# Start-up of the trunk kernel: the RMS statistics of the two input streams are reduced to per-token inverse roots before the first modulation products, so the two-bank PSUM pool can be shared

A Trainium2 kernel in Tile, reviewed for correctness before it was run.

## The reference

~~~python
import math
import jax, jax.numpy as jnp
from jax import lax
import numpy as np
D_MODEL = 1024
BATCH = 1
SEQ = 256
DEPTH = 2
GRID_W = 64
CTX_LEN = 256
N_MOD = 9
D_FF = int(math.ceil(8 * D_MODEL / 3 / 128)) * 128
FFN_RES = 0.5
ROPE_BASE = 10000.0
EPS = 1e-6
NEG_INF = -1e30
A_WIDTH = D_MODEL // 4
A_HEADS = 4
A_HEAD_DIM = A_WIDTH // A_HEADS
CHUNK = 128
B_WIDTH = D_MODEL // 2
B_HEADS = 4
B_V_DIM = B_WIDTH // B_HEADS
B_QK_DIM = B_V_DIM // 2
C_WIDTH = D_MODEL // 4
C_HEAD_DIM = 64
C_HEADS = C_WIDTH // C_HEAD_DIM
C_KV_HEADS = 2
C_GROUP = C_HEADS // C_KV_HEADS
WINDOW = 128
BLK = 128
D_MIX = A_WIDTH + B_WIDTH + C_WIDTH
W_UV_A = 2 * A_WIDTH
W_Q_B = B_HEADS * 2 * B_QK_DIM
W_Q_C = C_HEADS * C_HEAD_DIM
W_K_B = B_HEADS * 2 * B_QK_DIM
W_V_B = B_HEADS * B_V_DIM
W_K_C = C_KV_HEADS * C_HEAD_DIM
W_V_C = C_KV_HEADS * C_HEAD_DIM
IN_COLS = W_UV_A + W_Q_B + W_Q_C + W_K_B + W_V_B + W_K_C + W_V_C
KV_START = W_UV_A + W_Q_B + W_Q_C
SPLITS = (W_UV_A, W_UV_A + W_Q_B, KV_START, KV_START + W_K_B, KV_START + W_K_B + W_V_B,
          KV_START + W_K_B + W_V_B + W_K_C)
KV_SPLITS = (W_K_B, W_K_B + W_V_B, W_K_B + W_V_B + W_K_C)
kernel_name = 'hybrid_diffusion_trunk'
def rmsnorm(x, g):
    xf = x.astype(jnp.float32)
    y = xf * lax.rsqrt(jnp.mean(xf * xf, axis=-1, keepdims=True) + EPS)
    return (y * g.astype(jnp.float32)).astype(x.dtype)
def axial_rope_tables(rows, dim):
    row = jnp.repeat(jnp.arange(rows, dtype=jnp.float32), GRID_W)
    col = jnp.tile(jnp.arange(GRID_W, dtype=jnp.float32), rows)
    quarter = dim // 4
    inv = ROPE_BASE ** (-jnp.arange(quarter, dtype=jnp.float32) / quarter)
    ar = row[:, None] * inv[None, :]
    ac = col[:, None] * inv[None, :]
    ang = jnp.concatenate([ar, ar, ac, ac], axis=-1)
    return jnp.cos(ang), jnp.sin(ang)
def apply_rope(x, cos, sin):
    shape = (x.shape[1],) + (1,) * (x.ndim - 3) + (x.shape[-1],)
    cos = cos.reshape(shape).astype(x.dtype)
    sin = sin.reshape(shape).astype(x.dtype)
    x1, x2, x3, x4 = jnp.split(x, 4, axis=-1)
    rot = jnp.concatenate([-x2, x1, -x4, x3], axis=-1)
    return x * cos + rot * sin
def adaln_in(s, g_pre, shift, scale):
    return rmsnorm(s, g_pre) * (1 + scale) + shift
def adaln_out(s, y, g_post, gate, weight):
    return s + weight * gate * rmsnorm(y, g_post)
def swiglu(y, wg, wu, wd):
    return (jax.nn.silu(y @ wg) * (y @ wu)) @ wd
def ffn_sublayer(s, mod, j, g_pre, g_post, wg, wu, wd):
    y = adaln_in(s, g_pre, mod[..., 3 * j, :, :], mod[..., 3 * j + 1, :, :])
    return adaln_out(s, swiglu(y, wg, wu, wd), g_post, mod[..., 3 * j + 2, :, :], FFN_RES)
def chunk_gmlp(uv, v_gain, w_s, b_s):
    b_, l_, _ = uv.shape
    u, v = jnp.split(jax.nn.gelu(uv), 2, axis=-1)
    v = rmsnorm(v.reshape(b_, l_, A_HEADS, A_HEAD_DIM), v_gain)
    v = v.reshape(b_, l_ // CHUNK, CHUNK, A_HEADS, A_HEAD_DIM)
    mixed = jnp.einsum('hpq,bnqhc->bnphc', w_s, v) + b_s.T[:, :, None]
    return u * mixed.reshape(b_, l_, A_WIDTH)
def diff_softmax(q, k, v, lam):
    s = jnp.einsum('bqhmd,bkhmd->bhmqk', q, k).astype(jnp.float32) * (B_QK_DIM ** -0.5)
    p = jax.nn.softmax(s, axis=-1)
    w = p[:, :, 0] - lam * p[:, :, 1]
    return jnp.einsum('bhqk,bkhe->bqhe', w.astype(v.dtype), v)
def diff_attention_latent(q, k_all, v_all, lam):
    b_, l_ = q.shape[:2]
    nb = l_ // BLK
    qb = jnp.moveaxis(q.reshape((b_, nb, BLK) + q.shape[2:]), 1, 0)
    ob = lax.map(lambda qi: diff_softmax(qi, k_all, v_all, lam), qb)
    return jnp.moveaxis(ob, 0, 1).reshape((b_, l_) + ob.shape[3:])
def diff_post(o, g_sub, lam_init):
    return (rmsnorm(o, g_sub) * (1 - lam_init)).reshape(o.shape[0], o.shape[1], -1)
def swa_latent(q, k, v, kc, vc, sink):
    b_, l_ = q.shape[:2]
    nb = l_ // BLK
    qb = q.reshape(b_, nb, BLK, C_KV_HEADS, C_GROUP, C_HEAD_DIM)
    pad = ((0, 0), (1, 1), (0, 0), (0, 0), (0, 0))
    kp = jnp.pad(k.reshape(b_, nb, BLK, C_KV_HEADS, C_HEAD_DIM), pad)
    vp = jnp.pad(v.reshape(b_, nb, BLK, C_KV_HEADS, C_HEAD_DIM), pad)
    kband = jnp.concatenate([kp[:, :-2], kp[:, 1:-1], kp[:, 2:]], axis=2)
    vband = jnp.concatenate([vp[:, :-2], vp[:, 1:-1], vp[:, 2:]], axis=2)
    scale = C_HEAD_DIM ** -0.5
    s_band = jnp.einsum('bnqkgd,bnjkd->bnkgqj', qb, kband).astype(jnp.float32) * scale
    blk = jnp.arange(nb)
    qpos = blk[:, None] * BLK + jnp.arange(BLK)[None, :]
    kpos = (blk[:, None] - 1) * BLK + jnp.arange(3 * BLK)[None, :]
    valid = ((jnp.abs(qpos[:, :, None] - kpos[:, None, :]) <= WINDOW)
             & (kpos[:, None, :] >= 0) & (kpos[:, None, :] < l_))
    s_band = jnp.where(valid[None, :, None, None], s_band, NEG_INF)
    s_ctx = jnp.einsum('bnqkgd,bckd->bnkgqc', qb, kc).astype(jnp.float32) * scale
    s_sink = jnp.broadcast_to(sink.astype(jnp.float32)[None, None, :, :, None, None],
                              s_band.shape[:-1] + (1,))
    p = jax.nn.softmax(jnp.concatenate([s_band, s_ctx, s_sink], axis=-1), axis=-1)
    p_band = p[..., :3 * BLK].astype(v.dtype)
    p_ctx = p[..., 3 * BLK:-1].astype(v.dtype)
    out = (jnp.einsum('bnkgqj,bnjkd->bnqkgd', p_band, vband)
           + jnp.einsum('bnkgqc,bckd->bnqkgd', p_ctx, vc))
    return out.reshape(b_, l_, C_WIDTH)
def swa_context(q, kc, vc, sink):
    b_, l_ = q.shape[:2]
    s = jnp.einsum('bqkgd,bckd->bkgqc', q, kc).astype(jnp.float32) * (C_HEAD_DIM ** -0.5)
    s_sink = jnp.broadcast_to(sink.astype(jnp.float32)[None, :, :, None, None], s.shape[:-1] + (1,))
    p = jax.nn.softmax(jnp.concatenate([s, s_sink], axis=-1), axis=-1)[..., :-1]
    out = jnp.einsum('bkgqc,bckd->bqkgd', p.astype(vc.dtype), vc)
    return out.reshape(b_, l_, C_WIDTH)
def setup_inputs(seed: int = 0) -> dict:
    key = jax.random.key(seed)
    ks = jax.random.split(key, 19)
    f32 = jnp.float32
    nrm = lambda k, shape, s: jax.random.normal(k, shape, f32) * s
    return {
        'x': nrm(ks[0], (BATCH, SEQ, D_MODEL), 1.0),
        'c': nrm(ks[1], (BATCH, D_MODEL), 1.0),
        'ctx': nrm(ks[2], (BATCH, CTX_LEN, D_MODEL), 1.0),
        'c_ctx': nrm(ks[3], (D_MODEL,), 1.0),
        'w_mod': nrm(ks[4], (DEPTH, D_MODEL, N_MOD * D_MODEL), 0.5 * D_MODEL ** -0.5),
        'b_mod': nrm(ks[5], (DEPTH, N_MOD * D_MODEL), 0.01),
        'norm_pre': 1.0 + nrm(ks[6], (DEPTH, 3, D_MODEL), 0.02),
        'norm_post': 1.0 + nrm(ks[7], (DEPTH, 3, D_MODEL), 0.02),
        'ffn_w_gate': nrm(ks[8], (DEPTH, 2, D_MODEL, D_FF), D_MODEL ** -0.5),
        'ffn_w_up': nrm(ks[9], (DEPTH, 2, D_MODEL, D_FF), D_MODEL ** -0.5),
        'ffn_w_down': nrm(ks[10], (DEPTH, 2, D_FF, D_MODEL), D_FF ** -0.5),
        'w_in': nrm(ks[11], (DEPTH, D_MODEL, IN_COLS), D_MODEL ** -0.5),
        'w_out': nrm(ks[12], (DEPTH, D_MIX, D_MODEL), D_MIX ** -0.5),
        'gmlp_v_gain': 1.0 + nrm(ks[13], (DEPTH, A_HEADS, A_HEAD_DIM), 0.02),
        'gmlp_w_s': nrm(ks[14], (DEPTH, A_HEADS, CHUNK, CHUNK), CHUNK ** -0.5),
        'gmlp_b_s': nrm(ks[15], (DEPTH, A_HEADS, CHUNK), 0.02),
        'diff_lambda': nrm(ks[16], (DEPTH, 4, B_QK_DIM), 0.1),
        'diff_subln': 1.0 + nrm(ks[17], (DEPTH, B_V_DIM), 0.02),
        'swa_sink': nrm(ks[18], (DEPTH, C_HEADS), 0.5),
    }
def reference(x, c, ctx, c_ctx, w_mod, b_mod, norm_pre, norm_post, ffn_w_gate, ffn_w_up, ffn_w_down,
              w_in, w_out, gmlp_v_gain, gmlp_w_s, gmlp_b_s, diff_lambda, diff_subln, swa_sink):
    b_, l_, _ = x.shape
    c_len = ctx.shape[1]
    ROWS = l_ // GRID_W
    cos_b, sin_b = axial_rope_tables(ROWS, B_QK_DIM)
    cos_c, sin_c = axial_rope_tables(ROWS, C_HEAD_DIM)
    sc = jax.nn.silu(c)
    scc = jax.nn.silu(c_ctx)
    h = ctx
    for l in range(DEPTH):
        last = l == DEPTH - 1
        mod_x = (sc @ w_mod[l] + b_mod[l]).reshape(b_, N_MOD, 1, D_MODEL)
        mod_h = (scc @ w_mod[l] + b_mod[l]).reshape(N_MOD, 1, D_MODEL)
        lam_init = 0.8 - 0.6 * math.exp(-0.3 * l)
        lam_p = diff_lambda[l].astype(jnp.float32)
        lam = (jnp.exp(jnp.sum(lam_p[0] * lam_p[1])) - jnp.exp(jnp.sum(lam_p[2] * lam_p[3])) + lam_init)
        sink = swa_sink[l].reshape(C_KV_HEADS, C_GROUP)
        f0 = (norm_pre[l, 0], norm_post[l, 0], ffn_w_gate[l, 0], ffn_w_up[l, 0], ffn_w_down[l, 0])
        x = ffn_sublayer(x, mod_x, 0, *f0)
        h = ffn_sublayer(h, mod_h, 0, *f0)
        ax = adaln_in(x, norm_pre[l, 1], mod_x[:, 3], mod_x[:, 4])
        ah = adaln_in(h, norm_pre[l, 1], mod_h[3], mod_h[4])
        uv_x, qb_x, qc_x, kb_x, vb_x, kc_x, vc_x = jnp.split(ax @ w_in[l], SPLITS, axis=-1)
        if last:
            kb_h, vb_h, kc_h, vc_h = jnp.split(ah @ w_in[l][:, KV_START:], KV_SPLITS, axis=-1)
        else:
            uv_h, qb_h, qc_h, kb_h, vb_h, kc_h, vc_h = jnp.split(ah @ w_in[l], SPLITS, axis=-1)
        kb_h = kb_h.reshape(b_, c_len, B_HEADS, 2, B_QK_DIM)
        vb_h = vb_h.reshape(b_, c_len, B_HEADS, B_V_DIM)
        kc_h = kc_h.reshape(b_, c_len, C_KV_HEADS, C_HEAD_DIM)
        vc_h = vc_h.reshape(b_, c_len, C_KV_HEADS, C_HEAD_DIM)
        qb_x = apply_rope(qb_x.reshape(b_, l_, B_HEADS, 2, B_QK_DIM), cos_b, sin_b)
        kb_x = apply_rope(kb_x.reshape(b_, l_, B_HEADS, 2, B_QK_DIM), cos_b, sin_b)
        vb_x = vb_x.reshape(b_, l_, B_HEADS, B_V_DIM)
        qc_x = apply_rope(qc_x.reshape(b_, l_, C_KV_HEADS, C_GROUP, C_HEAD_DIM), cos_c, sin_c)
        kc_x = apply_rope(kc_x.reshape(b_, l_, C_KV_HEADS, C_HEAD_DIM), cos_c, sin_c)
        vc_x = vc_x.reshape(b_, l_, C_KV_HEADS, C_HEAD_DIM)
        o_a = chunk_gmlp(uv_x, gmlp_v_gain[l], gmlp_w_s[l], gmlp_b_s[l])
        k_all = jnp.concatenate([kb_h, kb_x], axis=1)
        v_all = jnp.concatenate([vb_h, vb_x], axis=1)
        o_b = diff_post(diff_attention_latent(qb_x, k_all, v_all, lam), diff_subln[l], lam_init)
        o_c = swa_latent(qc_x, kc_x, vc_x, kc_h, vc_h, sink)
        mix_x = jnp.concatenate([o_a, o_b, o_c], axis=-1) @ w_out[l]
        x = adaln_out(x, mix_x, norm_post[l, 1], mod_x[:, 5], 1.0)
        if not last:
            qb_h = qb_h.reshape(b_, c_len, B_HEADS, 2, B_QK_DIM)
            qc_h = qc_h.reshape(b_, c_len, C_KV_HEADS, C_GROUP, C_HEAD_DIM)
            oh_a = chunk_gmlp(uv_h, gmlp_v_gain[l], gmlp_w_s[l], gmlp_b_s[l])
            oh_b = diff_post(diff_softmax(qb_h, kb_h, vb_h, lam), diff_subln[l], lam_init)
            oh_c = swa_context(qc_h, kc_h, vc_h, sink)
            mix_h = jnp.concatenate([oh_a, oh_b, oh_c], axis=-1) @ w_out[l]
            h = adaln_out(h, mix_h, norm_post[l, 1], mod_h[5], 1.0)
        f1 = (norm_pre[l, 2], norm_post[l, 2], ffn_w_gate[l, 1], ffn_w_up[l, 1], ffn_w_down[l, 1])
        x = ffn_sublayer(x, mod_x, 2, *f1)
        if not last:
            h = ffn_sublayer(h, mod_h, 2, *f1)
    return x
_drawn_inputs = setup_inputs
def setup_inputs(seed=0):
    import zlib
    import numpy as np
    out = dict(_drawn_inputs(seed))
    spreads = {}
    factors = {'norm_pre': 4.333,
     'norm_post': 5.449,
     'gmlp_v_gain': 8.0,
     'gmlp_b_s': 8.0,
     'diff_subln': 41.712,
     'swa_sink': 8.0}
    for name, (base, spread) in spreads.items():
        noise = np.random.default_rng([zlib.crc32(name.encode()), seed]).standard_normal(out[name].shape)
        drawn = base * np.exp(spread * noise) if base else spread * noise
        out[name] = __import__('jax').numpy.asarray(drawn.astype(out[name].dtype))
    for name, factor in factors.items():
        out[name] = (out[name] * factor).astype(out[name].dtype)
    return out
~~~

## The kernel before

This version deadlocked:

~~~text
DeadlockException: Deadlock detected!
Tile pc34_238 (needed by I-239, InstMatmult from kernel.py::189) is waiting for a slot of tag 'c' of pool 'psc' (bufs=2); all of that tag's slots are held by pc6_136, pc7_137.
Tile stg51_332 (needed by I-333, InstDMACopy from kernel.py::129) is waiting for a slot of tag 'stg' of pool 'wst' (bufs=3); all of that tag's slots are held by stg32_234, stg38_266, stg50_330.
Tile gn956_6566 (needed by I-6567, InstDMACopy from kernel.py::476) is waiting for a slot of tag 'gn' of pool 'wk' (bufs=1); all of that tag's slots are held by gn73_451.
Tile bs957_6568 (needed by I-6569, InstDMACopy from kernel.py::479) is waiting for a slot of tag 'bs' of pool 'wk' (bufs=1); all of that tag's slots are held by bs74_453.
If the tiles on a line above must be live at the same time, raise bufs= for their tag or give some of them another tag.
  line 792, in kernel: with tile.TileContext(nc) as tc:
~~~

~~~python
import math
from contextlib import ExitStack
import numpy as np
import concourse.bass as bass
import concourse.tile as tile
from concourse import mybir
from concourse.masks import make_identity
from concourse._compat import with_exitstack
F32 = mybir.dt.float32
F32R = mybir.dt.float32r
AF = mybir.ActivationFunctionType
ALU = mybir.AluOpType
AX = mybir.AxisListType
PSUM = bass.MemoryType.PSUM
P = 128
D = 1024
SEQ = 256
CTX = 256
NT = SEQ + CTX
DEPTH = 2
KB = D // P
DFF = 2816
GRID_W = 64
EPS = 1e-6
NEG_INF = -1e30
QSCALE = 0.125
GELU_C = math.sqrt(2.0 / math.pi)
ROPE_BASE = 10000.0
U0, GV0, QB0, QC0, KB0, VB0, KC0, VC0 = 0, 256, 512, 1024, 1280, 1792, 2304, 2432
PHASES = ((0, 8), (8, 8), (16, 6))
XS = (0, SEQ)
HS = (SEQ, NT)
def rope_tables():
    rows = SEQ // GRID_W
    row = np.repeat(np.arange(rows, dtype=np.float32), GRID_W)
    col = np.tile(np.arange(GRID_W, dtype=np.float32), rows)
    quarter = 16
    inv = np.float32(ROPE_BASE) ** (-np.arange(quarter, dtype=np.float32) / np.float32(quarter))
    ar = row[:, None] * inv[None, :]
    ac = col[:, None] * inv[None, :]
    ang = np.concatenate([ar, ar, ac, ac], axis=-1).astype(np.float32)
    sign = np.repeat(np.array([-1, 1, -1, 1], np.float32), quarter)
    cos = np.cos(ang).T
    sin = (np.sin(ang) * sign[None, :]).T
    t = np.stack([np.concatenate([cos, cos], 0), np.concatenate([sin, sin], 0)], axis=1)
    return np.ascontiguousarray(t.astype(np.float32))
@with_exitstack
def trunk(ctx: ExitStack, tc: tile.TileContext, x, c, cx, c_ctx, w_mod, b_mod, norm_pre, norm_post,
          w_gate, w_up, w_down, w_in, w_out, v_gain, w_s, b_s, diff_lambda, diff_subln, swa_sink,
          rope, out):
    nc = tc.nc
    const = ctx.enter_context(tc.tile_pool(name="const", bufs=1))
    big = ctx.enter_context(tc.tile_pool(name="big", bufs=1))
    wst = ctx.enter_context(tc.tile_pool(name="wst", bufs=3))
    wsp = ctx.enter_context(tc.tile_pool(name="wsp", bufs=3))
    wk = ctx.enter_context(tc.tile_pool(name="wk", bufs=2))
    sm = ctx.enter_context(tc.tile_pool(name="sm", bufs=4))
    psa = ctx.enter_context(tc.tile_pool(name="psa", bufs=4, space=PSUM))
    psb = ctx.enter_context(tc.tile_pool(name="psb", bufs=2, space=PSUM))
    psc = ctx.enter_context(tc.tile_pool(name="psc", bufs=2, space=PSUM))
    cnt = [0]
    def nm(s):
        cnt[0] += 1
        return f"{s}{cnt[0]}"
    def pa():
        return psa.tile([P, 512], F32, tag="a", name=nm("pa"))
    def pb():
        return psb.tile([P, 512], F32, tag="b", name=nm("pb"))
    def pc():
        return psc.tile([P, 512], F32, tag="c", name=nm("pc"))
    def f32(ap):
        return ap.bitcast(F32)
    def split_lo(lo, full, hi):
        nc.vector.tensor_tensor(lo, full, f32(hi), op=ALU.subtract)
    ident = const.tile([P, P], F32, name="ident")
    make_identity(nc, ident)
    ones = const.tile([P, P], F32, name="ones")
    nc.vector.memset(ones, 1.0)
    negh = const.tile([P, 8], F32, name="negh")
    nc.vector.memset(negh, -0.5)
    sel = const.tile([P, 2], F32, name="sel")
    nc.vector.tensor_reduce(sel, ident.rearrange("p (j r) -> p r j", r=32)[:, 0:2, :],
                            axis=AX.X, op=ALU.add)
    sel1 = const.tile([P, 1], F32, name="sel1")
    nc.vector.tensor_copy(sel1, sel[:, 0:1])
    mask = const.tile([P, 2, P], F32, name="mask")
    nc.gpsimd.memset(mask, 0.0)
    nc.gpsimd.affine_select(mask[:, 0, :], mask[:, 0, :], pattern=[[-1, P]], compare_op=ALU.is_ge,
                            fill=NEG_INF, base=0, channel_multiplier=1)
    nc.gpsimd.affine_select(mask[:, 1, :], mask[:, 1, :], pattern=[[1, P]], compare_op=ALU.is_ge,
                            fill=NEG_INF, base=0, channel_multiplier=-1)
    S = big.tile([P, KB, NT], F32, name="S")
    Yh = big.tile([P, KB, NT], F32R, name="Yh")
    Yl = big.tile([P, KB, NT], F32R, name="Yl")
    coef = const.tile([P, DEPTH, 9, KB, 2], F32, name="coef")
    rows = wk.tile([P, P], F32, tag="of", name="rows")
    nc.sync.dma_start(rows[0:8, :], c[0].rearrange("(r p) -> r p", p=P))
    nc.sync.dma_start(rows[8:16, :], c_ctx.rearrange("(r p) -> r p", p=P))
    nc.sync.dma_start(rows[16:64, :], norm_pre.rearrange("l j (r p) -> (l j r) p", p=P))
    nc.sync.dma_start(rows[64:112, :], norm_post.rearrange("l j (r p) -> (l j r) p", p=P))
    nc.sync.dma_start(rows[112:114, :], diff_subln)
    par = const.tile([P, 114], F32, name="par")
    pt = pc()
    nc.tensor.transpose(pt[:, 0:114], rows[0:114, :], ident[0:114, 0:114])
    nc.vector.tensor_copy(par, pt[:, 0:114])
    npre = par[:, 16:64].rearrange("p (l j b) -> p l j b", l=DEPTH, j=3)
    npost = par[:, 64:112].rearrange("p (l j b) -> p l j b", l=DEPTH, j=3)
    sT = const.tile([P, KB, 32], F32, name="sT")
    nc.gpsimd.memset(sT, 0.0)
    th = sm.tile([P, 16], F32, tag="th", name="th")
    nc.scalar.activation(th, par[:, 0:16], AF.Tanh, scale=0.5)
    si = sm.tile([P, 16], F32, tag="th", name="si")
    nc.vector.scalar_tensor_tensor(si, th, 1.0, par[:, 0:16], op0=ALU.add, op1=ALU.mult)
    nc.vector.tensor_scalar(sT[:, :, 0:2], si.rearrange("p (s k) -> p k s", s=2), 0.5, None,
                            op0=ALU.mult)
    bm = const.tile([P, DEPTH, 72], F32, name="bm")
    def load_bm(l):
        r = wk.tile([P, P], F32, tag="of", name=nm("bmr"))
        nc.sync.dma_start(r[0:72, :], b_mod[l].rearrange("(r p) -> r p", p=P))
        t = pc()
        nc.tensor.transpose(t[:, 0:72], r[0:72, :], ident[0:72, 0:72])
        nc.vector.tensor_copy(bm[:, l, :], t[:, 0:72])
    load_bm(0)
    def stage(src_list, nk, ncol, slot="stg"):
        pool = wst if slot == "stg" else wsp
        st = pool.tile([P, 2048], F32, tag=slot, name=nm(slot))
        v = st[:, 0:nk * ncol].rearrange("p (k c) -> p k c", k=nk)
        for c0, c1, src in src_list:
            nc.sync.dma_start(v[:, :, c0:c1], src.rearrange("(k p) c -> p k c", p=P))
        return v
    def wchunk(src_list, nk, ncol, pair=False, into=None):
        v = stage(src_list, nk, ncol)
        if into is not None:
            hi, lo = into
        else:
            hi = wsp.tile([P, 2048], F32R, tag="hi", name=nm("hi"))[:, 0:nk * ncol].rearrange(
                "p (k c) -> p k c", k=nk)
            lo = wsp.tile([P, 2048], F32R, tag="lo", name=nm("lo"))[:, 0:nk * ncol].rearrange(
                "p (k c) -> p k c", k=nk)
        if pair:
            v4 = v.rearrange("p k (v g d) -> p k v g d", v=2, g=2)
            for g in range(2):
                hv = hi[:, :, g * P:(g + 1) * P].rearrange("p k (v d) -> p k v d", v=2)
                lv = lo[:, :, g * P:(g + 1) * P].rearrange("p k (v d) -> p k v d", v=2)
                nc.scalar.activation(hv, v4[:, :, :, g, :], AF.Copy)
                split_lo(lv, v4[:, :, :, g, :], hv)
            return hi, lo
        cut = [0, nk // 4, nk // 2, nk // 2 + nk // 4, nk] if nk >= 8 else [0, nk // 2, nk]
        for a, b in zip(cut, cut[1:]):
            nc.scalar.activation(hi[:, a:b, :], v[:, a:b, :], AF.Copy)
            split_lo(lo[:, a:b, :], v[:, a:b, :], hi[:, a:b, :])
        return hi, lo
    def acc3(o, terms):
        n = 3 * len(terms)
        i = 0
        for ah, al, bh, bl in terms:
            for r in (bh, bl):
                nc.tensor.matmul(o, lhsT=ah, rhs=r, start=(i == 0), stop=(i == n - 1))
                i += 1
        for ah, al, bh, bl in terms:
            nc.tensor.matmul(o, lhsT=al, rhs=bh, start=(i == 0), stop=(i == n - 1))
            i += 1
    def acc3_multi(groups):
        nk = len(groups[0][1])
        for k in range(nk):
            for o, terms, first in groups:
                ah, _, bh, bl = terms[k]
                nc.tensor.matmul(o, lhsT=ah, rhs=bh, start=(first and k == 0), stop=False,
                                 skip_group_check=True)
                nc.tensor.matmul(o, lhsT=ah, rhs=bl, start=False, stop=False,
                                 skip_group_check=True)
        for o, terms, first in groups:
            for k in range(nk):
                _, al, bh, _ = terms[k]
                nc.tensor.matmul(o, lhsT=al, rhs=bh, start=False, stop=(k == nk - 1),
                                 skip_group_check=True)
    def yterms(w, f0, s, src=None):
        hi, lo = w
        ah, al = src if src is not None else (Yh, Yl)
        return [(hi[:, k, f0:f0 + P], lo[:, k, f0:f0 + P], ah[:, k, s[0]:s[1]], al[:, k, s[0]:s[1]])
                for k in range(hi.shape[1])]
    def mod_pair(l, qb, slots=("stg", "stg")):
        v = [stage([(0, 256, w_mod[l, :, (q * KB + b) * P:(q * KB + b + 2) * P])], KB, 256, sl)
             for (q, b), sl in zip(qb, slots)]
        t = pc()
        for i in range(4):
            for j in range(4):
                k = 4 * (j % 2) + i
                nc.tensor.matmul(t[32 * j:32 * j + 32, 0:256], lhsT=sT[:, k, :],
                                 rhs=v[j // 2][:, k, :], start=(i == 0), stop=(i == 3),
                                 tile_position=(0, 32 * j))
        ev = wk.tile([P, 256], F32, tag="t256", name=nm("modev"))
        nc.scalar.activation(ev, t[:, 0:256], AF.Copy)
        u = pc()
        tmp = sm.tile([P, 2, 2, 2], F32, tag="modt", name=nm("modt"))
        for i in range(2):
            nc.tensor.transpose(u[:, i * P:(i + 1) * P], ev[:, i * P:(i + 1) * P], ident)
        for i in range(2):
            nc.vector.tensor_reduce(
                tmp[:, :, i, :],
                u[:, i * P:(i + 1) * P].rearrange("p (c j r) -> p c r j", c=2, j=2)[:, :, 0:2, :],
                axis=AX.X, op=ALU.add)
        def bc(ap):
            return ap.unsqueeze(2).to_broadcast([P, 2, 2])
        for n, (q, b) in enumerate(qb):
            dst = coef[:, l, q, b:b + 2, :]
            tn = tmp[:, n, :, :]
            j, kind = q // 3, q % 3
            bias = bc(bm[:, l, q * KB + b:q * KB + b + 2])
            if kind == 0:
                nc.vector.tensor_tensor(dst, tn, bias, op=ALU.add)
                continue
            nc.vector.tensor_tensor(tn, tn, bias, op=ALU.add)
            if kind == 1:
                nc.vector.scalar_tensor_tensor(dst, tn, 1.0, bc(npre[:, l, j, b:b + 2]),
                                               op0=ALU.add, op1=ALU.mult)
            else:
                nc.vector.scalar_tensor_tensor(dst, tn, 1.0 if j == 1 else 0.5,
                                               bc(npost[:, l, j, b:b + 2]), op0=ALU.mult,
                                               op1=ALU.mult)
    def mod_pairs(j):
        return ([[(3 * j, b), (3 * j + 1, b)] for b in range(0, KB, 2)]
                + [[(3 * j + 2, b), (3 * j + 2, b + 2)] for b in range(0, KB, 4)])
    modq = []
    def step(n=1):
        for _ in range(n):
            if modq:
                f = modq.pop(0)
                f()
    class Stat:
        def __init__(self, s):
            self.s = s
            self.nb = (s[1] - s[0]) // P
            self.ps = pc()
            self.n = 0
            self.sq = []
        def add(self, src):
            w = self.s[1] - self.s[0]
            sq = wk.tile([P, 256], F32, tag="sq", name=nm("sq"), bufs=5)[:, 0:w]
            nc.scalar.activation(sq, src, AF.Square)
            self.sq.append(sq)
            self.n += 1
            if self.n % 4 == 0:
                for j in range(4):
                    nc.tensor.matmul(self.ps[32 * j:32 * j + 32, 0:w], lhsT=ones[:, 0:32],
                                     rhs=self.sq[j], start=(self.n == 4), stop=(self.n == KB),
                                     tile_position=(0, 32 * j))
                self.sq = []
        def rms(self, eps):
            nb = self.nb
            row = wk.tile([P, 256], F32, tag="t256", name=nm("row"))
            nc.scalar.activation(row[:, 0:nb * P], self.ps[:, 0:nb * P], AF.Copy)
            tot = pc()
            for b in range(nb):
                nc.tensor.matmul(tot[:, b:b + 1], lhsT=row[:, b * P:(b + 1) * P], rhs=sel1,
                                 start=True, stop=True)
            v = sm.tile([P, 4], F32, tag="v", name=nm("v"))[:, 0:nb]
            nc.vector.tensor_scalar(v, tot[:, 0:nb], 1.0 / D, eps, op0=ALU.mult, op1=ALU.add)
            r = sm.tile([P, 4], F32, tag="r", name=nm("r"))[:, 0:nb]
            nc.gpsimd.tensor_tensor(r, v, negh[:, 0:nb], op=ALU.pow)
            R = pc()
            for b in range(nb):
                nc.tensor.matmul(R[:, b * P:(b + 1) * P],
                                 lhsT=r[:, b:b + 1].to_broadcast([P, P]), rhs=ident, start=True,
                                 stop=True)
            return R[:, 0:nb * P]
    def sidx(s):
        return 0 if s[0] < SEQ else 1
    def residual(s, Z, zst, l, j, eps, stat):
        R = zst.rms(eps)
        st2 = Stat(s) if stat else None
        for b in range(KB):
            t = Z[:, b, s[0]:s[1]]
            nc.vector.scalar_tensor_tensor(t, t,
                                           coef[:, l, 3 * j + 2, b, sidx(s):sidx(s) + 1], R,
                                           op0=ALU.mult, op1=ALU.mult)
            sv = S[:, b, s[0]:s[1]]
            eng = nc.gpsimd if b % 2 else nc.vector
            eng.tensor_tensor(sv, sv, t, op=ALU.add)
            if stat:
                st2.add(sv)
        return st2
    def affine(s, st, l, j, Z):
        R = st.rms(EPS)
        i = sidx(s)
        for b in range(KB):
            t = Z[:, b, s[0]:s[1]]
            nc.vector.scalar_tensor_tensor(t, S[:, b, s[0]:s[1]],
                                           coef[:, l, 3 * j + 1, b, i:i + 1], R, op0=ALU.mult,
                                           op1=ALU.mult)
            sh = coef[:, l, 3 * j, b, i:i + 1]
            yh = Yh[:, b, s[0]:s[1]]
            nc.scalar.activation(yh, t, AF.Identity, bias=sh)
            nc.vector.scalar_tensor_tensor(Yl[:, b, s[0]:s[1]], t, sh, f32(yh), op0=ALU.add,
                                           op1=ALU.subtract)
    def project_last(chunks, terms_of, Z, streams, add, l, j, eps, nxt):
        def evac(z, db, s):
            zv = Z[:, db, s[0]:s[1]]
            if add:
                nc.vector.tensor_tensor(zv, z, zv, op=ALU.add)
            else:
                nc.vector.tensor_copy(zv, z)
        ws = {}
        for s in streams:
            st = Stat(s)
            for cc in range(4):
                if cc not in ws:
                    ws[cc] = chunks(cc, len(streams) > 1)
                for i in range(2):
                    z = pb()
                    n = s[1] - s[0]
                    acc3(z[:, 0:n], terms_of(ws[cc], i * P, s))
                    evac(z[:, 0:n], 2 * cc + i, s)
                    st.add(Z[:, 2 * cc + i, s[0]:s[1]])
                if s == streams[-1]:
                    ws.pop(cc)
            st2 = residual(s, Z, st, l, j, eps, nxt is not None)
            if nxt is not None:
                affine(s, st2, nxt[0], nxt[1], Z)
    fin = {}
    def down_tokens(l, e, pi, f0, nf, Z, Uh, Ul):
        j = 2 * e
        zf = Z.rearrange("p b t -> p (b t)").rearrange("p (u t d) -> p u t d", u=2, t=2)
        ZT, ST = zf[:, 0], zf[:, 1]
        if pi == 0:
            gp = wk.tile([P, D], F32, tag="p", name=nm("gp"), bufs=3)
            for hf in range(2):
                t = pc()
                for i in range(4):
                    nc.tensor.matmul(t[:, i * P:(i + 1) * P],
                                     lhsT=coef[:, l, 3 * j + 2, 4 * hf + i, 0:1].to_broadcast([P, P]),
                                     rhs=ident, start=True, stop=True)
                nc.scalar.activation(gp[:, hf * 512:(hf + 1) * 512], t, AF.Copy)
                for tb in range(2):
                    t = pc()
                    for i in range(4):
                        nc.tensor.transpose(t[:, i * P:(i + 1) * P],
                                            S[:, hf * 4 + i, tb * P:(tb + 1) * P], ident)
                    nc.scalar.activation(ST[:, tb, hf * 512:(hf + 1) * 512], t, AF.Copy)
            fin["gp"] = gp
        gp = fin["gp"]
        final = pi == len(PHASES) - 1
        hn = nf // 2
        if final:
            ss = sm.tile([P, 2, 2], F32, tag="fss", name=nm("fss"), bufs=1)
        for hf in range(2):
            cs = slice(hf * 512, (hf + 1) * 512)
            ws = [wchunk([(0, 512, w_down[l, e, (f0 + i * hn) * P:(f0 + (i + 1) * hn) * P, cs])],
                         hn, 512) for i in range(2)]
            for tb in range(2):
                z = pb()
                acc3(z, [(Uh[:, f, tb * P:(tb + 1) * P], Ul[:, f, tb * P:(tb + 1) * P],
                          ws[f // hn][0][:, f % hn, :], ws[f // hn][1][:, f % hn, :])
                         for f in range(nf)])
                zv = ZT[:, tb, cs]
                if pi == 0:
                    nc.scalar.activation(zv, z, AF.Copy)
                    continue
                nc.vector.tensor_tensor(zv, z, zv, op=ALU.add)
                if not final:
                    continue
                sq = wk.tile([P, 512], F32, tag="a", name=nm("zsq"))
                nc.scalar.activation(sq, zv, AF.Square, accum_out=ss[:, tb, hf:hf + 1])
                nc.vector.tensor_tensor(zv, zv, gp[:, cs], op=ALU.mult)
                if hf == 0:
                    continue
                v = sm.tile([P, 4], F32, tag="v", name=nm("v"))
                nc.vector.tensor_tensor(v[:, 0:1], ss[:, tb, 0:1], ss[:, tb, 1:2], op=ALU.add)
                nc.vector.tensor_scalar(v[:, 0:1], v[:, 0:1], 1.0 / D, 4.0 * EPS, op0=ALU.mult,
                                        op1=ALU.add)
                r = sm.tile([P, 4], F32, tag="r", name=nm("r"))
                nc.gpsimd.tensor_tensor(r[:, 0:1], v[:, 0:1], negh[:, 0:1], op=ALU.pow)
                for hh in range(2):
                    c2 = slice(hh * 512, (hh + 1) * 512)
                    nc.vector.scalar_tensor_tensor(ST[:, tb, c2], ZT[:, tb, c2], r[:, 0:1],
                                                   ST[:, tb, c2], op0=ALU.mult, op1=ALU.add)
                    nc.sync.dma_start(out[0, tb * P:(tb + 1) * P, c2], ST[:, tb, c2])
    def ffn(l, e, streams, nxt):
        j = 2 * e
        full = (streams[-1][0], streams[0][1])
        n = full[1] - full[0]
        Z = big.tile([P, KB, NT], F32, tag="Z", name=nm("Z"))
        Uh = Ul = None
        def hidden(g, u, f, s):
            n = s[1] - s[0]
            ta = wk.tile([P, 2, 512], F32, tag="p", name=nm("ta"), bufs=3)
            t, a = ta[:, 0, 0:n], ta[:, 1, 0:n]
            nc.scalar.activation(t, g, AF.Tanh, scale=0.5)
            nc.vector.scalar_tensor_tensor(a, t, 1.0, g, op0=ALU.add, op1=ALU.mult)
            nc.vector.tensor_tensor(a, a, u, op=ALU.mult)
            uh = Uh[:, f, s[0]:s[1]]
            nc.scalar.activation(uh, a, AF.Copy)
            split_lo(Ul[:, f, s[0]:s[1]], a, uh)
        for pi, (f0, nf) in enumerate(PHASES):
            Uh = big.tile([P, KB, NT], F32R, tag="Uh", name=nm("Uh"))
            Ul = big.tile([P, KB, NT], F32R, tag="Ul", name=nm("Ul"))
            for fp in range(0, nf, 2):
                cs = (f0 + fp) * P
                two = pi == 0 and fp == 0 and len(streams) > 1
                if pi == 0 and fp == 2 and len(streams) > 1:
                    continue
                def gate_up(cs, into=None):
                    return (wchunk([(0, 256, w_gate[l, e, :, cs:cs + 256])], KB, 256, into=into),
                            wchunk([(0, 256, w_up[l, e, :, cs:cs + 256])], KB, 256))
                wg, wu = gate_up(cs)
                if two:
                    into = [t[:, 4:8, :].rearrange("p a (b c) -> p (a b) c", b=2)
                            for t in (Uh, Ul)]
                    second = gate_up(cs + 256, into)
                    for s in streams:
                        for f, (g_, u_) in ((0, (wg, wu)), (2, second)):
                            gus = [pa(), pa()]
                            groups = []
                            for w, c0 in ((g_, 0), (u_, 256)):
                                for i in range(2):
                                    groups.append((gus[i][:, c0:c0 + 256], yterms(w, i * P, s),
                                                   c0 == 0))
                            acc3_multi(groups)
                            for i in range(2):
                                hidden(gus[i][:, 0:256], gus[i][:, 256:512], f + i, s)
                    step(1)
                else:
                    for i in range(2):
                        g = pa()
                        acc3(g[:, 0:n], yterms(wg, i * P, full))
                        u = pa()
                        acc3(u[:, 0:n], yterms(wu, i * P, full))
                        hidden(g[:, 0:n], u[:, 0:n], fp + i, full)
                step(1)
            if nxt is None:
                down_tokens(l, e, pi, f0, nf, Z, Uh, Ul)
                continue
            def chunks(cc, keep=False, f0=f0, nf=nf):
                into = [t[:, 0:nf, 0:256] for t in (Yh, Yl)] if keep and cc == 3 else None
                return wchunk([(0, 256, w_down[l, e, f0 * P:(f0 + nf) * P, cc * 256:cc * 256 + 256])],
                              nf, 256, into=into)
            def terms_of(w, d0, s):
                return yterms(w, d0, s, (Uh, Ul))
            if pi < len(PHASES) - 1:
                for cc in range(4):
                    w = chunks(cc)
                    for i in range(2):
                        z = pb()
                        acc3(z[:, 0:n], terms_of(w, i * P, full))
                        zv = Z[:, 2 * cc + i, full[0]:full[1]]
                        if pi == 0:
                            nc.scalar.activation(zv, z[:, 0:n], AF.Copy)
                        else:
                            nc.vector.tensor_tensor(zv, z[:, 0:n], zv, op=ALU.add)
                    step(1)
            else:
                project_last(chunks, terms_of, Z, streams, True, l, j, 4.0 * EPS, nxt)
    shmask = [(i + 16) % 32 for i in range(32)]
    ropet = const.tile([P, 2, SEQ], F32, name="ropet")
    pl = {}
    def mix_params(l):
        lam_init = 0.8 - 0.6 * math.exp(-0.3 * l)
        dl = wk.tile([P, 2, 2, 64], F32, tag="t256", name=nm("dl"))
        nc.sync.dma_start(dl.rearrange("p a b d -> p (a b d)"),
                          diff_lambda[l].rearrange("a d -> (a d)").partition_broadcast(P))
        pr = wk.tile([P, 2, 64], F32, tag="t256", name=nm("pr"))
        nc.vector.tensor_tensor(pr, dl[:, :, 0, :], dl[:, :, 1, :], op=ALU.mult)
        e = sm.tile([P, 2], F32, tag="le", name=nm("le"))
        nc.vector.tensor_reduce(e, pr, axis=AX.X, op=ALU.add)
        nc.scalar.activation(e, e, AF.Exp)
        nl = const.tile([P, 1], F32, name=nm("nlam"))
        nc.vector.tensor_tensor(nl, e[:, 1:2], e[:, 0:1], op=ALU.subtract)
        nc.vector.tensor_scalar(nl, nl, -lam_init, None, op0=ALU.add)
        gs = const.tile([P, 1], F32, name=nm("gsub"))
        nc.vector.tensor_scalar(gs, par[:, 112 + l:113 + l], 1.0 - lam_init, None, op0=ALU.mult)
        sk = const.tile([P, 4], F32, name=nm("sink"))
        nc.sync.dma_start(sk, swa_sink[l].partition_broadcast(P))
        nsk = const.tile([P, 4], F32, name=nm("nsink"))
        nc.vector.tensor_scalar(nsk, sk, -1.0, None, op0=ALU.mult)
        gn = wk.tile([P, 256], F32, tag="gn", name=nm("gn"), bufs=1)
        nc.sync.dma_start(gn, v_gain[l].rearrange("h d -> (h d)").partition_broadcast(P))
        bs = wk.tile([P, 2, P], F32, tag="bs", name=nm("bs"), bufs=1)
        for h in range(4):
            nc.sync.dma_start(bs[64 * (h % 2):64 * (h % 2) + 64, h // 2, :],
                              b_s[l, h].partition_broadcast(64))
        wr = wst.tile([P, 4, P], F32, tag="stg", name=nm("wr"))
        nc.sync.dma_start(wr, w_s[l].rearrange("h p q -> p h q"))
        t = pc()
        for h in range(4):
            nc.tensor.transpose(t[:, h * P:(h + 1) * P], wr[:, h, :], ident)
        wT = wk.tile([P, 4, P], F32, tag="wsT", name=nm("wsT"), bufs=1)
        nc.scalar.activation(wT.rearrange("p h q -> p (h q)"), t, AF.Copy)
        pl[l] = dict(nl=nl, gs=gs, sk=sk, nsk=nsk, gn=gn, bs=bs, wT=wT)
    def mixing(l, streams, qstreams, nxt):
        last = len(qstreams) == 1
        mp = pl[l]
        qf = (qstreams[-1][0], qstreams[0][1])
        qtb = list(range(qf[0] // P, qf[1] // P))
        full = (0, NT)
        QK = big.tile([P, KB, NT], F32, tag="Uh", name=nm("QK"))
        VGt = big.tile([P, KB, NT], F32, tag="Z", name=nm("VG"))
        VGf = VGt.rearrange("p b t -> p (b t)")
        VG = VGf[:, 0:4 * 896].rearrange("p (t c) -> p t c", t=4)
        W = w_in[l]
        def rope_evac(dst, ps, scale):
            scr = wk.tile([P, 256], F32, tag="t256", name=nm("scr"))
            nc.scalar.activation(scr, ps, AF.Copy, scale=scale)
            sh = wk.tile([P, 256], F32, tag="t256", name=nm("shf"))
            nc.vector.stream_shuffle(sh, scr, shmask)
            nc.gpsimd.tensor_tensor(scr, scr, ropet[:, 0, :], op=ALU.mult)
            nc.vector.tensor_tensor(sh, sh, ropet[:, 1, :], op=ALU.mult)
            nc.vector.tensor_tensor(dst, sh, scr, op=ALU.add)
        def fm(w, f0, s):
            ps = pa()
            n = s[1] - s[0]
            acc3(ps[:, 0:n], yterms(w, f0, s))
            return ps[:, 0:n]
        def put(dst, ps, s, scale):
            if s[0] < SEQ:
                rope_evac(dst[:, 0:SEQ], ps[:, 0:SEQ], scale)
            if s[1] > SEQ:
                o = SEQ - s[0] if s[0] < SEQ else 0
                nc.scalar.activation(dst[:, SEQ:NT], ps[:, o:o + CTX], AF.Copy, scale=scale)
        def cols(c0, n, into=None):
            return wchunk([(0, n, W[:, c0:c0 + n])], KB, n, into=into)
        tmpw = big.tile([P, 2, KB, 256], F32R, tag="Ul", name=nm("tmpw"))
        wkq = []
        for i in range(2):
            wkq.append((cols(KB0 + 256 * i, 256), 2 * i, 1.0))
            wkq.append((cols(QB0 + 256 * i, 256, (tmpw[:, 0], tmpw[:, 1]) if i else None),
                        4 + 2 * i, QSCALE))
        for s in streams:
            for hf in range(2):
                groups = []
                dsts = []
                for w, d0, sc in wkq[2 * hf:2 * hf + 2]:
                    if d0 >= 4 and s not in qstreams:
                        continue
                    bank = pa()
                    for i in range(2):
                        ps = bank[:, i * 256:(i + 1) * 256]
                        groups.append((ps, yterms(w, i * P, s), i == 0))
                        dsts.append((QK[:, d0 + i, :], ps, s, sc))
                acc3_multi(groups)
                for d in dsts:
                    put(*d)
        CU = big.tile([P, KB, NT], F32, tag="Ul", name=nm("CU"))
        wv = [wchunk([(0, 512, W[kk * 512:(kk + 1) * 512, VB0:VB0 + 512])], 4, 512)
              for kk in range(2)]
        def tok_terms(w2, tb, n):
            r = []
            for kk in range(2):
                for k in range(4):
                    kq = kk * 4 + k
                    r.append((Yh[:, kq, tb * P:(tb + 1) * P], Yl[:, kq, tb * P:(tb + 1) * P],
                              w2[kk][0][:, k, 0:n], w2[kk][1][:, k, 0:n]))
            return r
        for tb in range(4):
            ps = pa()
            acc3(ps, tok_terms(wv, tb, 512))
            nc.scalar.activation(VG[:, tb, 0:512], ps, AF.Copy)
        OB = [CU[:, 5 + tb, :].rearrange("p (h e) -> p h e", h=4) for tb in range(3)]
        OB.append(VGf[:, 3584:4096].rearrange("p (h e) -> p h e", h=4))
        SSB = wk.tile([P, 4, 4], F32, tag="ssb", name=nm("ssb"), bufs=1)
        def soft_T(p, nkb):
            t = pc()
            for kb in range(nkb):
                nc.tensor.transpose(t[:, kb * P:(kb + 1) * P], p[:, kb * P:(kb + 1) * P], ident)
            pT = wk.tile([P, 512], F32, tag="a", name=nm("pT"))
            nc.scalar.activation(pT[:, 0:nkb * P], t[:, 0:nkb * P], AF.Copy)
            return pT
        def keys_of(tb):
            return (0, NT) if tb < 2 else (SEQ, NT)
        alt = [0]
        def unit_b(h, tb):
            alt[0] += 1
            bank = pa if alt[0] % 2 else pb
            k0, k1 = keys_of(tb)
            n = k1 - k0
            p = wk.tile([P, 2, 512], F32, tag="p", name=nm("p"), bufs=3)
            mx = sm.tile([P, 2], F32, tag="mx", name=nm("mx"))
            ss = sm.tile([P, 2], F32, tag="ss", name=nm("ss"))
            for m in range(2):
                sc = bank()
                nc.tensor.matmul(sc[:, 0:n],
                                 lhsT=QK[64 * m:64 * m + 64, 4 + h, tb * P:(tb + 1) * P],
                                 rhs=QK[64 * m:64 * m + 64, h, k0:k1], start=True, stop=True)
                nc.vector.tensor_reduce(mx[:, m:m + 1], sc[:, 0:n], axis=AX.X, op=ALU.max,
                                        negate=True)
                nc.scalar.activation(p[:, m, 0:n], sc[:, 0:n], AF.Exp, bias=mx[:, m:m + 1],
                                     accum_out=ss[:, m:m + 1])
            rs = sm.tile([P, 2], F32, tag="rs", name=nm("rs"))
            nc.vector.reciprocal(rs, ss)
            nc.vector.tensor_tensor(rs[:, 1:2], rs[:, 1:2], mp["nl"], op=ALU.mult)
            nc.vector.tensor_scalar(p[:, 0, 0:n], p[:, 0, 0:n], rs[:, 0:1], None, op0=ALU.mult)
            nc.vector.scalar_tensor_tensor(p[:, 0, 0:n], p[:, 1, 0:n], rs[:, 1:2], p[:, 0, 0:n],
                                           op0=ALU.mult, op1=ALU.add)
            nkb = n // P
            pT = soft_T(p[:, 0, :], nkb)
            o = pc()
            for kb in range(nkb):
                nc.tensor.matmul(o[:, 0:P], lhsT=pT[:, kb * P:(kb + 1) * P],
                                 rhs=VG[:, k0 // P + kb, h * P:(h + 1) * P], start=(kb == 0),
                                 stop=(kb == nkb - 1))
            sq = wk.tile([P, 256], F32, tag="sq", name=nm("sq"), bufs=5)
            nc.scalar.activation(sq[:, 0:P], o[:, 0:P], AF.Square,
                                 accum_out=SSB[:, tb, h:h + 1])
            nc.vector.tensor_copy(OB[tb][:, h, :], o[:, 0:P])
        def post_b(tb):
            v = sm.tile([P, 4], F32, tag="v", name=nm("v"))
            nc.vector.tensor_scalar(v, SSB[:, tb, :], 1.0 / P, EPS, op0=ALU.mult, op1=ALU.add)
            r = sm.tile([P, 4], F32, tag="r", name=nm("r"))
            nc.gpsimd.tensor_tensor(r, v, negh[:, 0:4], op=ALU.pow)
            t = pc()
            for h in range(4):
                nc.vector.tensor_scalar(OB[tb][:, h, :], OB[tb][:, h, :], r[:, h:h + 1], None,
                                        op0=ALU.mult)
                nc.tensor.transpose(t[:, h * P:(h + 1) * P], OB[tb][:, h, :], ident)
            tv = t.rearrange("p (h q) -> p h q", h=4)
            oh = Yh[:, 2:6, tb * P:(tb + 1) * P]
            nc.scalar.activation(oh, tv, AF.Copy, scale=mp["gs"])
            nc.vector.scalar_tensor_tensor(Yl[:, 2:6, tb * P:(tb + 1) * P], tv, mp["gs"], f32(oh),
                                           op0=ALU.mult, op1=ALU.subtract)
        def unit_c(kv, tb):
            k0, k1 = keys_of(tb)
            n = k1 - k0
            nkb = n // P
            o = pc()
            for g in range(2):
                hd = kv * 2 + g
                sc = pa() if g else pb()
                nc.tensor.matmul(sc[:, 0:n],
                                 lhsT=CU[64 * kv:64 * kv + 64, 1 + g, tb * P:(tb + 1) * P],
                                 rhs=CU[64 * kv:64 * kv + 64, 0, k0:k1], start=True,
                                 stop=(tb >= 2), skip_group_check=True)
                if tb < 2:
                    ob = 1 - tb
                    nc.tensor.matmul(sc[:, ob * P:(ob + 1) * P], lhsT=ident, rhs=mask[:, tb, :],
                                     start=False, stop=True, skip_group_check=True)
                mx = sm.tile([P, 2], F32, tag="mx", name=nm("mx"))
                ss = sm.tile([P, 2], F32, tag="ss", name=nm("ss"))
                nc.vector.tensor_reduce(mx[:, 0:1], sc[:, 0:n], axis=AX.X, op=ALU.max, negate=True)
                nc.vector.tensor_tensor(mx[:, 0:1], mx[:, 0:1], mp["nsk"][:, hd:hd + 1], op=ALU.min)
                p = wk.tile([P, 2, 512], F32, tag="p", name=nm("p"), bufs=3)
                nc.scalar.activation(p[:, 0, 0:n], sc[:, 0:n], AF.Exp, bias=mx[:, 0:1],
                                     accum_out=ss[:, 0:1])
                nc.scalar.activation(ss[:, 1:2], mp["sk"][:, hd:hd + 1], AF.Exp, bias=mx[:, 0:1])
                nc.vector.tensor_tensor(ss[:, 0:1], ss[:, 0:1], ss[:, 1:2], op=ALU.add)
                rs = sm.tile([P, 2], F32, tag="rs", name=nm("rs"))
                nc.vector.reciprocal(rs[:, 0:1], ss[:, 0:1])
                nc.vector.tensor_scalar(p[:, 0, 0:n], p[:, 0, 0:n], rs[:, 0:1], None, op0=ALU.mult)
                pT = soft_T(p[:, 0, :], nkb)
                for kb in range(nkb):
                    vc = VG[:, k0 // P + kb, 768 + kv * 64:768 + kv * 64 + 64]
                    nc.tensor.matmul(o[64 * g:64 * g + 64, 0:P], lhsT=vc,
                                     rhs=pT[:, kb * P:(kb + 1) * P], start=(kb == 0),
                                     stop=(kb == nkb - 1))
            of = wk.tile([P, P], F32, tag="of", name=nm("of"))
            nc.vector.tensor_copy(of, o[:, 0:P])
            oh = Yh[:, 6 + kv, tb * P:(tb + 1) * P]
            nc.scalar.activation(oh, of, AF.Copy)
            split_lo(Yl[:, 6 + kv, tb * P:(tb + 1) * P], of, oh)
        def gelu2(dst, ps, n):
            xq = wk.tile([P, 2, 512], F32, tag="p", name=nm("gx"), bufs=3)
            xs, q = xq[:, 0, 0:n], xq[:, 1, 0:n]
            nc.scalar.activation(xs, ps, AF.Copy)
            nc.scalar.activation(q, ps, AF.Square)
            nc.vector.tensor_scalar(q, q, 0.044715, 1.0, op0=ALU.mult, op1=ALU.add)
            nc.vector.tensor_tensor(q, q, xs, op=ALU.mult)
            nc.scalar.activation(q, q, AF.Tanh, scale=GELU_C)
            nc.vector.scalar_tensor_tensor(dst, q, 1.0, xs, op0=ALU.add, op1=ALU.mult)
        def gate_norm(tb):
            gv = VG[:, tb, 512:768]
            g4 = gv.rearrange("p (h d) -> p h d", h=4)
            sq = wk.tile([P, 256], F32, tag="sq", name=nm("sq"), bufs=5)
            nc.scalar.activation(sq, gv, AF.Square)
            v = sm.tile([P, 4], F32, tag="v", name=nm("v"))
            nc.vector.tensor_reduce(v, sq.rearrange("p (h d) -> p h d", h=4), axis=AX.X, op=ALU.add)
            nc.vector.tensor_scalar(v, v, 1.0 / 64, 4.0 * EPS, op0=ALU.mult, op1=ALU.add)
            r = sm.tile([P, 4], F32, tag="r", name=nm("r"))
            nc.gpsimd.tensor_tensor(r, v, negh[:, 0:4], op=ALU.pow)
            nc.vector.tensor_tensor(g4, g4, r.unsqueeze(2).to_broadcast([P, 4, 64]), op=ALU.mult)
            nc.vector.tensor_tensor(gv, gv, mp["gn"], op=ALU.mult)
        def spatial(tb):
            for pr in range(2):
                o = pc()
                for i in range(2):
                    h = 2 * pr + i
                    nc.tensor.matmul(o[64 * i:64 * i + 64, 0:P],
                                     lhsT=VG[:, tb, 512 + h * 64:512 + h * 64 + 64],
                                     rhs=mp["wT"][:, h, :], start=True, stop=True)
                of = wk.tile([P, P], F32, tag="of", name=nm("of"))
                nc.vector.tensor_tensor(of, o[:, 0:P], mp["bs"][:, pr, :], op=ALU.add)
                nc.vector.scalar_tensor_tensor(of, CU[:, 3 + pr, tb * P:(tb + 1) * P], 0.5, of,
                                               op0=ALU.mult, op1=ALU.mult)
                oh = Yh[:, pr, tb * P:(tb + 1) * P]
                nc.scalar.activation(oh, of, AF.Copy)
                split_lo(Yl[:, pr, tb * P:(tb + 1) * P], of, oh)
        order = [(h, tb) for h in range(2) for tb in qtb]
        rest = [(h, tb) for h in range(2, 4) for tb in qtb]
        def some(lst, k):
            for _ in range(min(k, len(lst))):
                unit_b(*lst.pop(0))
        some(order, 2)
        some(order, 2)
        wgv = [wchunk([(0, 256, W[kk * 512:(kk + 1) * 512, GV0:GV0 + 256]),
                       (256, 384, W[kk * 512:(kk + 1) * 512, VC0:VC0 + 128])], 4, 384)
               for kk in range(2)]
        for tb in range(4):
            ps = pa()
            if tb in qtb:
                acc3(ps[:, 0:384], tok_terms(wgv, tb, 384))
                gelu2(VG[:, tb, 512:768], ps[:, 0:256], 256)
                nc.scalar.activation(VG[:, tb, 768:896], ps[:, 256:384], AF.Copy)
            else:
                acc3(ps[:, 0:P], [(a, b, w[:, 256:384], v[:, 256:384])
                                  for a, b, w, v in tok_terms(wgv, tb, 384)])
                nc.scalar.activation(VG[:, tb, 768:896], ps[:, 0:P], AF.Copy)
        some(order, 8)
        wkc = cols(KC0, P)
        put(CU[:, 0, :], fm(wkc, 0, full), full, 1.0)
        some(rest, 2)
        wqc = wchunk([(0, 256, W[:, QC0:QC0 + 256])], KB, 256, pair=True)
        for g in range(2):
            put(CU[:, 1 + g, :], fm(wqc, g * P, qf), qf, QSCALE)
        some(rest, 2)
        wu = cols(U0, 256)
        for i in range(2):
            gelu2(CU[:, 3 + i, qf[0]:qf[1]], fm(wu, i * P, qf), qf[1] - qf[0])
        for tb in qtb:
            gate_norm(tb)
        some(rest, 8)
        for tb in qtb:
            for kv in range(2):
                unit_c(kv, tb)
            post_b(tb)
            spatial(tb)
        Z = big.tile([P, KB, NT], F32, tag="Z", name=nm("Z"))
        def chunks(cc, keep=False):
            into = None
            if keep and cc == 3:
                into = [big.tile([P, KB, 256], F32R, tag=t, name=nm("wo")) for t in ("Uh", "Ul")]
            return wchunk([(0, 256, w_out[l, :, cc * 256:cc * 256 + 256])], KB, 256, into=into)
        project_last(chunks, yterms, Z, qstreams, False, l, 1, EPS, nxt)
    both = (HS, XS)
    xin = []
    Z0 = big.tile([P, KB, NT], F32, tag="Z", name="Z0")
    for src in (x[0], cx[0]):
        t = wsp.tile([P, 2, D], F32, tag="hi" if len(xin) else "lo", name=nm("xin"))
        nc.sync.dma_start(t, src.rearrange("(t p) d -> p t d", p=P))
        xin.append(t)
    st0 = {s: Stat(s) for s in both}
    for db in range(KB):
        t = pa()
        for i in range(4):
            nc.tensor.transpose(t[:, i * P:(i + 1) * P],
                                xin[i // 2][:, i % 2, db * P:(db + 1) * P], ident)
        nc.vector.tensor_copy(S[:, db, :], t)
        for s in both:
            st0[s].add(S[:, db, s[0]:s[1]])
    for qb, slots in zip(mod_pairs(0), (("stg", "hi"), ("stg", "lo"), ("hi", "lo"), ("stg", "stg"))):
        mod_pair(0, qb, slots)
    nc.sync.dma_start(ropet, rope)
    for s in both:
        affine(s, st0[s], 0, 0, Z0)
    for l in range(DEPTH):
        for j in range(3):
            if l == 1 and j == 0:
                modq.append(lambda: load_bm(1))
            for qb in mod_pairs(j)[4 if l == 0 and j == 0 else 0:]:
                modq.append(lambda l=l, qb=qb: mod_pair(l, qb))
    mix_params(0)
    ffn(0, 0, both, (0, 1, None))
    mixing(0, both, both, (0, 2, None))
    mix_params(1)
    ffn(0, 1, both, (1, 0, None))
    step(len(modq))
    ffn(1, 0, both, (1, 1, None))
    mixing(1, both, (XS,), (1, 2, None))
    ffn(1, 1, (XS,), None)
_INS = ['x', 'c', 'ctx', 'c_ctx', 'w_mod', 'b_mod', 'norm_pre', 'norm_post', 'ffn_w_gate', 'ffn_w_up',
        'ffn_w_down', 'w_in', 'w_out', 'gmlp_v_gain', 'gmlp_w_s', 'gmlp_b_s', 'diff_lambda',
        'diff_subln', 'swa_sink']
def kernel(**inputs):
    import concourse.bacc as _bacc
    from concourse.bass_utils import run_bass_kernel_spmd as _run
    nc = _bacc.Bacc("TRN2", target_bir_lowering=False, num_devices=1)
    arrays, args = {}, []
    def add(name, a):
        arrays[name] = a
        args.append(nc.dram_tensor(name, a.shape, mybir.dt.from_np(a.dtype),
                                   kind="ExternalInput").ap())
    for name in _INS:
        add(f"in_{name}_dram", np.ascontiguousarray(inputs[name]))
    add("rope_dram", rope_tables())
    args.append(nc.dram_tensor("out_0_dram", (1, SEQ, D), F32, kind="ExternalOutput").ap())
    with tile.TileContext(nc) as tc:
        trunk(tc, *args)
    r = _run(nc, [arrays], core_ids=[0])
    return r.results[0]["out_0_dram"]
~~~

## The change

The prologue accumulates sums of squares for the latent and context streams in two PSUM tiles, then computes the first modulation coefficients in the same two-slot pool, then normalises. The change splits `Stat.rms` into `root`, which reduces the PSUM sums to a small SBUF tile `r`, and the remainder, which broadcasts `r` over partitions. Calling `root(EPS)` for both streams ahead of `mod_pair` frees both banks, while later callers of `rms` compute the root on demand as before.

~~~diff
--- before.py
+++ after.py
@@ -233,8 +233,9 @@
             self.nb = (s[1] - s[0]) // P
             self.ps = pc()
             self.n = 0
             self.sq = []
+            self.r = None
         def add(self, src):
             w = self.s[1] - self.s[0]
             sq = wk.tile([P, 256], F32, tag="sq", name=nm("sq"), bufs=5)[:, 0:w]
             nc.scalar.activation(sq, src, AF.Square)
@@ -245,9 +246,9 @@
                     nc.tensor.matmul(self.ps[32 * j:32 * j + 32, 0:w], lhsT=ones[:, 0:32],
                                      rhs=self.sq[j], start=(self.n == 4), stop=(self.n == KB),
                                      tile_position=(0, 32 * j))
                 self.sq = []
-        def rms(self, eps):
+        def root(self, eps):
             nb = self.nb
             row = wk.tile([P, 256], F32, tag="t256", name=nm("row"))
             nc.scalar.activation(row[:, 0:nb * P], self.ps[:, 0:nb * P], AF.Copy)
             tot = pc()
@@ -257,8 +258,14 @@
             v = sm.tile([P, 4], F32, tag="v", name=nm("v"))[:, 0:nb]
             nc.vector.tensor_scalar(v, tot[:, 0:nb], 1.0 / D, eps, op0=ALU.mult, op1=ALU.add)
             r = sm.tile([P, 4], F32, tag="r", name=nm("r"))[:, 0:nb]
             nc.gpsimd.tensor_tensor(r, v, negh[:, 0:nb], op=ALU.pow)
+            self.r = r
+        def rms(self, eps):
+            nb = self.nb
+            if self.r is None:
+                self.root(eps)
+            r = self.r
             R = pc()
             for b in range(nb):
                 nc.tensor.matmul(R[:, b * P:(b + 1) * P],
                                  lhsT=r[:, b:b + 1].to_broadcast([P, P]), rhs=ident, start=True,
@@ -752,8 +759,10 @@
                                 xin[i // 2][:, i % 2, db * P:(db + 1) * P], ident)
         nc.vector.tensor_copy(S[:, db, :], t)
         for s in both:
             st0[s].add(S[:, db, s[0]:s[1]])
+    for s in both:
+        st0[s].root(EPS)
     for qb, slots in zip(mod_pairs(0), (("stg", "hi"), ("stg", "lo"), ("hi", "lo"), ("stg", "stg"))):
         mod_pair(0, qb, slots)
     nc.sync.dma_start(ropet, rope)
     for s in both:
~~~

## The check

The check is the build for the chip, then a run in the instruction-level simulator with its race detector on. The run must end, and the outputs must be finite and agree with the reference within bounds. The ways it can end:

A. it passes
B. a data race: two accesses to the same memory (SBUF, PSUM or DRAM) that nothing orders, a PSUM bank conflict among them
C. a semaphore race: a wait that different increments can meet, or an increment or clear that is not ordered with a wait and can change what the wait sees
D. deadlock or hang: instructions wait on each other for ever, whether the build finds the cycle, the simulator stops, or the run times out
E. NaN or inf turns up in an output or on the way
F. wrong values: finite, but they differ from the reference by more than the check allows
G. a read of memory that was never written or still holds another tile's data, or an access out of bounds
H. the build refuses the kernel: no space, an operand or instruction that the hardware rules do not allow, or a check of the builder such as low-precision accumulation
I. the chip stops the program with an error

## The review, before the run

**The reported cycle.** `psc` has two slots. In the old order `st0[HS].ps` and `st0[XS].ps` held both, and their only reader, the copy into `row`, sat in `affine`. `affine` also needs `coef` from `mod_pair`, which was waiting for `t = pc()`. The `stg` wait in the report follows from that stall. The `gn` and `bs` lines are layer 1 loads waiting for layer 0 readers.

**`psc` after the change, in code order.**
- `root(HS)`: `row` is the last read of HS `ps`, so `tot` takes that slot beside XS `ps`. That makes two.
- `root(XS)`: XS `ps` is released by its `row`, and HS `tot` was released by `v`. At most two.
- `mod_pair`: `t` is released by `ev`, then `u`. At most two.
- `affine`: `self.r` is set, so only `R` is allocated.

**Other `psc` users.**
- `residual` holds `R` while `st2.ps` fills, with `zst.ps` and `tot` already gone: two.
- `unit_c` holds `o` from g=0 while the g=1 `soft_T` needs `t`: two.
- `unit_b`, `post_b`, `spatial`, `mix_params` and `down_tokens` need at most two.
- No `step()` falls inside `project_last`, so no modulation product interrupts an open `Stat`.

**Longer life of `r`.** Two tiles of tag `r` (bufs=4) now live across four `mod_pair` calls, which allocate neither `r` nor `v`.

**`sq`, the least trusted place.** `st0` interleaves both streams, so six squares exist by db=2 against `bufs=5`. Strict program order across all engines would stall. The matmul `rhs=self.sq[j]` for j=0 needs only the first square and can issue early, which frees a slot. The earlier report supports this: `pc6` and `pc7` had both been written, and no `sq` tile was waiting.

**`stg`, `hi`, `lo`.** The prologue uses three `hi` tiles (one `xin`, two stages), three `lo`, and at most two `stg` in any one `mod_pair`. The doubled first FFN step keeps three weight pairs in `wsp` and the fourth in `Uh/Ul[:, 4:8]`, while `hidden` writes blocks 0..3. `project_last` keeps three pairs plus the `cc == 3` one. That one is in `Yh/Yl[:, 0:nf, 0:256]` or fresh `Uh`/`Ul` tiles. HS runs first and its `affine` touches only columns 256..511.

**PSUM bits.** `Stat` and `mod_pair` write four 32-partition quadrants, each with its own start. The skill's PSUM page says start clears bits per bank and quadrant, so they do not disturb each other. In `acc3_multi` only the first group of a bank starts, and the second half finds clear bits and overwrites. In `tot`, the second start clears bits, not data.

**Values.** `sel1` is one at partitions 0, 32, 64 and 96, so `tot` adds the four partials once. `root(EPS)` uses the same epsilon as the `affine` call that consumes it. Other `Stat` objects have `r` None, so they still use the epsilon passed to `rms` (`4.0 * EPS` for the doubled FFN output). Masks, rope signs, the lambda sign, the sink, the q pairing and the halved gelu and silu agree with the reference.

**Coefficient order.** 33 queued items meet 19 steps per two-stream FFN. All of layer 0 and `load_bm(1)` finish in the first, and the rest finish before layer 1 is used.

**Unwritten reads.** `row` and `ev` cover all 128 partitions, the padding of `sT` is zeroed, and partial tiles are read only where written.

**Space.** PSUM is 4+2+2 = 8 banks. SBUF comes to about 205 KiB of roughly 208 KiB: tight, and unchanged by the edit.

**Ordering.** Every access goes through pool tiles, so dependencies are tracked, including the `r` handoff from GpSimd to TensorE.

The remaining doubt is that the previous version never ran, so no earlier run vouches for the rest.

A 81%, B 2%, C 1%, D 6%, E 1%, F 4%, G 1%, H 3%, I 1%

Forecast: A

## The result

The version passed the check.

## Why

**The old cycle.** The counter in `nm` identifies the tiles in the report. `pt` takes `pc1`, `load_bm(0)` takes 2 and 3, and the two `xin` tiles take 4 and 5, so `pc6` and `pc7` are the `ps` banks of the two `st0` objects. The eight `db` trips use three names each, 8 to 31. The first `mod_pair` then names `stg32`, a second stage, and `pc34`, which is its `t`.

In code order, the `st0` matmuls write `pc6` and `pc7` first. `mod_pair` writes `pc34` later. The copy that reads `pc6` and `pc7`, inside the old `rms`, comes later still, in `affine`. So `t` waited for a bank whose last reader stood behind it. The copy needs neither `coef` nor a `psc` slot, but it could not be moved ahead: it writes `row`, of tag `t256`, and tiles of one tag are first written in code order. The `ev` tiles of the `mod_pair` calls come before `row` in that tag, and the first `ev` copies `t`. The `stg` line follows from the stalled `mod_pair` calls. The `gn` and `bs` lines are the second `mix_params` call waiting for readers of the first.

**The change.** `st0[s].root(EPS)` puts `nc.scalar.activation(row[:, 0:nb * P], self.ps[:, 0:nb * P], AF.Copy)` ahead of `mod_pair`. What remains alive is `self.r = r` in SBUF. In the prologue `psc` then needs at most two slots:
- `tot` of the first stream beside the second stream's `ps`;
- `tot` of the second stream after a bank is free;
- `t`, then `u`, in each `mod_pair`;
- only `R` in each `affine`.

The before and after runs differ in this edit alone, so they decide the point.

**Slips to watch for (not run).**
- Without `if self.r is None`, `affine` would read `self.ps` a second time, and both banks would again be held across `mod_pair`.
- The same loop placed after the `mod_pair` loop would restore the old order.
- A different epsilon in `root` would be kept silently, because `rms(EPS)` uses its argument only when `r` is None.

**`r` in flight.** Two `r` tiles live across the four `mod_pair` calls. The tag has four slots, and no `mod_pair` allocates one. GpSimd writes `r` and TensorE reads it; both go through the pool tile, so the dependency is tracked.

**`sq`.** Its sixth square is the second stream's at `db` = 2, and `bufs=5`. The matmul that frees the first square is written later, after the first stream's fourth `add`. Of the squares it needs only `self.sq[0]`, so it can be issued early. The old report named no `sq` waiter, and the new version passed.

**Shared banks.** In `acc3_multi` only the first group of a bank starts (`c0 == 0` in `ffn`, `i == 0` in `mixing`). The second finds its bits clear and overwrites. A start on the second group would clear the first group's bits and lose its partial sum.

**Coefficients.** The queue holds 2+6+6+1+18 = 33 items and each two-stream FFN steps 19 times. The first FFN reaches layer 0, `load_bm(1)` and the four layer 1 pairs that `affine` needs after the second FFN.

**Not settled.** By count, one freed bank would also have served `mod_pair`, since `u` is written after `t` is copied out. Whether `root` for a single stream is enough was not run. The error margin against the bounds is not shown.

## On a chip

A simulator pass does not show how close the chip's own tanh and exp come. The Trainium skill's "ScalarE: Activation LUTs" page gives a generation budget of 400 ULP for exp and 4 for tanh, and nothing shown says whether the simulator models those tables. Timing and the precision of the split F32R products on a chip are likewise not run.

## The review in hindsight

The review was right. The deciding step was to list the users of `psc` in code order and find the last read of each bank: "`row` is the last read of HS `ps`, so `tot` takes that slot beside XS `ps`." It also checked that no later `psc` user needs three slots, which the old report could not show because the build had stopped earlier.

It named `sq` as the least trusted place and closed it with two arguments: the early matmul depends on one square only, and the old report lists no `sq` waiter. Counting `nm` names would have tied `pc6`, `pc7` and `pc34` to their code lines and made that use of the report firmer.

One real weakness is the line "Masks, rope signs, the lambda sign, the sink, the q pairing and the halved gelu and silu agree with the reference." It gives no working. The review also does not discuss the accuracy of the hi/lo products in `acc3`, which omit the low-by-low term. The pass covers both, but the text alone does not let a reader verify them. Its account of the old cycle is also incomplete: it points to `coef`, which the copy into `row` does not need, and does not say that the order of tag `t256` kept that copy behind the first `ev`.

## What to carry to other kernels

When a pool of few slots deadlocks, write its tiles in code order and mark the last reader of each; a holder whose last reader stands behind the waiter is the first suspect. Ready work may be reordered, as with `sq` here, so also find what keeps that reader from running early, such as its place in the order of another tag. Moving that reader forward and keeping only a small SBUF result can break the cycle without more banks. After such a move, check that no later path reads the old tile again, that the cached value was made with the parameters its consumer expects, and that its tag has slots for the longer life.
